# A change to a kernel

A Trainium2 kernel in Tile. Each change is traced through the code before it is run; then its result is given, and at the end why.

## The inputs

From the reference program:

~~~python
D_MODEL = 2048
BATCH = 1
SEQ = 256
DEPTH = 2
N_EVEN = (DEPTH + 1) // 2
N_ODD = DEPTH // 2
NORM_EPS = 1e-6
ATTN_GROUPS = ((128, 1), (512, 4), (2048, 16))
ATTN_HEADS_PER_GROUP = 8
ATTN_HEAD_DIM = 64
ATTN_BLOCK = 128
ATTN_GROUP_WIDTH = ATTN_HEADS_PER_GROUP * ATTN_HEAD_DIM
ATTN_QKV_WIDTH = 3 * len(ATTN_GROUPS) * ATTN_GROUP_WIDTH
ATTN_OUT_WIDTH = ATTN_GROUP_WIDTH
POOL_WINDOWS = (2, 4, 8, 16)
POOL_GROUP_WIDTH = D_MODEL // 16
POOL_WIDTH = len(POOL_WINDOWS) * POOL_GROUP_WIDTH
EVEN_IN_WIDTH = ATTN_QKV_WIDTH + POOL_WIDTH
EVEN_OUT_WIDTH = ATTN_OUT_WIDTH + POOL_WIDTH
SSM_EXPAND = 2
SSM_D_INNER = SSM_EXPAND * D_MODEL
SSM_HEAD_DIM = 64
SSM_HEADS = SSM_D_INNER // SSM_HEAD_DIM
SSM_GROUPS = 8
SSM_STATE = 128
SSM_CONV = 4
SSM_CHUNK = 128
SSM_CONV_DIM = SSM_D_INNER + 2 * SSM_GROUPS * SSM_STATE
SSM_IN_WIDTH = SSM_D_INNER + SSM_CONV_DIM + SSM_HEADS
FFN_HIDDEN = 4 * D_MODEL
kernel_name = "hybrid_dilated_attn_pool_ssd_adaln"
def setup_inputs(seed: int = 0) -> dict:
    key = jax.random.key(seed)
    ks = jax.random.split(key, 24)
    f32 = jnp.float32
    nrm = lambda k, shape, scale: jax.random.normal(k, shape, f32) * scale
    D = D_MODEL
    dt0 = jnp.exp(jax.random.uniform(ks[16], (N_ODD, SSM_HEADS), f32, minval=math.log(1e-3), maxval=math.log(1e-1)))
    return {
        "x": nrm(ks[0], (BATCH, SEQ, D), 1.0),
        "c": nrm(ks[1], (BATCH, D), 1.0),
        "ada_w": nrm(ks[2], (DEPTH, D, 6 * D), 0.5 * D ** -0.5),
        "ada_b": nrm(ks[3], (DEPTH, 6 * D), 0.02),
        "norm_mix": 1.0 + nrm(ks[4], (DEPTH, D), 0.02),
        "norm_ffn": 1.0 + nrm(ks[5], (DEPTH, D), 0.02),
        "ffn_w1": nrm(ks[6], (DEPTH, D, FFN_HIDDEN), D ** -0.5),
        "ffn_w2": nrm(ks[7], (DEPTH, FFN_HIDDEN, D), FFN_HIDDEN ** -0.5),
        "even_w_in": nrm(ks[8], (N_EVEN, D, EVEN_IN_WIDTH), D ** -0.5),
        "pool_w": nrm(ks[9], (N_EVEN, len(POOL_WINDOWS), POOL_GROUP_WIDTH, POOL_GROUP_WIDTH), POOL_GROUP_WIDTH ** -0.5),
        "pool_scale": 1.0 + nrm(ks[10], (N_EVEN, POOL_WIDTH), 0.02),
        "even_w_out": nrm(ks[11], (N_EVEN, EVEN_OUT_WIDTH, D), EVEN_OUT_WIDTH ** -0.5),
        "ssm_w_in": nrm(ks[12], (N_ODD, D, SSM_IN_WIDTH), D ** -0.5),
        "ssm_conv_w": nrm(ks[13], (N_ODD, SSM_CONV, SSM_CONV_DIM), SSM_CONV ** -0.5),
        "ssm_conv_b": nrm(ks[14], (N_ODD, SSM_CONV_DIM), 0.02),
        "ssm_dt_bias": dt0 + jnp.log(-jnp.expm1(-dt0)),
        "ssm_a_log": jnp.log(jax.random.uniform(ks[15], (N_ODD, SSM_HEADS), f32, minval=1.0, maxval=16.0)),
        "ssm_d": 1.0 + nrm(ks[17], (N_ODD, SSM_HEADS), 0.02),
        "ssm_norm": 1.0 + nrm(ks[18], (N_ODD, SSM_D_INNER), 0.02),
        "ssm_w_out": nrm(ks[19], (N_ODD, SSM_D_INNER, D), SSM_D_INNER ** -0.5),
        "final_norm": 1.0 + nrm(ks[20], (D,), 0.02),
    }
def setup_inputs(seed=0):
    import zlib
    import numpy as np
    out = dict(_drawn_inputs(seed))
    spreads = {}
    factors = {'norm_mix': 6.122,
     'norm_ffn': 4.403,
     'pool_scale': 8.0,
     'ssm_conv_b': 64.0,
     'ssm_d': 64.0,
     'ssm_norm': 64.0,
     'final_norm': 8.182}
    for name, (base, spread) in spreads.items():
        noise = np.random.default_rng([zlib.crc32(name.encode()), seed]).standard_normal(out[name].shape)
        drawn = base * np.exp(spread * noise) if base else spread * noise
        out[name] = __import__('jax').numpy.asarray(drawn.astype(out[name].dtype))
    for name, factor in factors.items():
        out[name] = (out[name] * factor).astype(out[name].dtype)
    return out
~~~

## The kernel

This version passes the check below. Parts that the changes do not touch are left out, as marked.

~~~python
from contextlib import ExitStack
import concourse.bass as bass
import concourse.tile as tile
from concourse import mybir
from concourse.masks import make_identity
from concourse._compat import with_exitstack
F32 = mybir.dt.float32
F32R = mybir.dt.float32r
AF = mybir.ActivationFunctionType
ALU = mybir.AluOpType
PSUM = bass.MemoryType.PSUM
DRAM = bass.MemoryType.DRAM
P = 128
T = 256
D = 2048
KT = D // P
EPS = 1e-6
GROUPS = 8
BOOST = 0
WINDOWS = (2, 4, 8, 16)
C_NMIX, C_NFFN, C_FIN, C_ADAB = 0, 32, 64, 80
C_PSCALE = C_ADAB + 192
C_CW = C_PSCALE + 4
C_CB = C_CW + 192
C_SNORM = C_CB + 48
C_DTB = C_SNORM + 32
C_ALOG = C_DTB + 1
C_SKIP = C_ALOG + 64
C_ALL = C_SKIP + 64
@with_exitstack
def trunk(ctx, tc, xT, cb, adaT, par, m0, m1, tri_in, icnt, pw_in,
          wvu, wqk, wo, sdt, sx, sz_in, swo, w1, w1w, w2, out, stop=None):
    nc = tc.nc
    V, S, G, PE, SP = nc.vector, nc.scalar, nc.gpsimd, nc.tensor, nc.sync
    const = ctx.enter_context(tc.tile_pool(name="const", bufs=1))
    wp = ctx.enter_context(tc.tile_pool(name="weights", bufs=4))
    tp = ctx.enter_context(tc.tile_pool(name="temps", bufs=2))
    sp = ctx.enter_context(tc.tile_pool(name="small", bufs=4))
    accp = ctx.enter_context(tc.tile_pool(name="accp", bufs=5, space=PSUM))
    misc = ctx.enter_context(tc.tile_pool(name="miscp", bufs=3, space=PSUM))
    dram = ctx.enter_context(tc.tile_pool(name="scratch", bufs=1, space=DRAM))
    ones = const.tile([P, P], F32, name="ones")
    V.memset(ones, 1.0)
    x = [const.tile([P, 4, T], F32, name=f"x{i}") for i in range(4)]
    crow = wp.tile([P, D], F32, name="raw")
# ... lines 46 to 48 left out
    prm = const.tile([P, C_ALL], F32, name="prm")
    SP.dma_start(prm, par)
    cond = const.tile([P, D], F32, name="cond")
    for j in range(4):
        ps = misc.tile([P, 512], F32, name="mp")
        PE.matmul(ps, ones[0:1, :], crow[0:1, j * 512:(j + 1) * 512], start=True, stop=True)
        S.activation(cond[:, j * 512:(j + 1) * 512], ps, AF.Silu)
    tri = const.tile([P, P], F32, name="tri")
    SP.dma_start(tri, tri_in)
    ident = const.tile([P, P], F32, name="ident")
    make_identity(nc, ident)
    mhalf = const.tile([P, 2], F32, name="mhalf")
    V.memset(mhalf, -0.5)
    def xk(kt):
        return x[kt // 4][:, kt % 4, :]
    def pcol(c, n=1):
        return prm[:, c:c + n]
    SH1, SC1, G1, SH2, SC2, G2 = range(6)
    acc_ada = [const.tile([P, 96], F32, name=f"ada{l}") for l in range(2)]
    mod = [[const.tile([P, KT], F32, name=f"mod{l}_{i}") for i in range(6)] for l in range(2)]
    def ada_tile(l, i, kt):
        raw = wp.tile([P, D], F32, name="raw")
        SP.dma_start(raw, adaT[l, i * KT + kt])
        V.scalar_tensor_tensor(raw, raw, 1.0, cond, op0=ALU.mult, op1=ALU.mult,
                               accum_out=acc_ada[l][:, i * KT + kt:i * KT + kt + 1])
    def ada_finish(l, i, k0, n):
        src = acc_ada[l][:, i * KT + k0:i * KT + k0 + n]
        bias = pcol(C_ADAB + l * 96 + i * KT + k0, n)
        dst = mod[l][i][:, k0:k0 + n]
        if i in (SC1, SC2):
            tmp = sp.tile([P, 4], F32, name="adatmp")
            V.scalar_tensor_tensor(tmp[:, 0:n], src, 1.0, bias, op0=ALU.add, op1=ALU.add)
            V.tensor_tensor(dst, tmp[:, 0:n], pcol((C_NMIX if i == SC1 else C_NFFN) + l * KT + k0, n), op=ALU.mult)
        else:
            V.tensor_tensor(dst, src, bias, op=ALU.add)
    def ada_jobs(l, kinds, n=4):
        jobs = []
        for k0 in range(0, KT, n):
            for kt in range(k0, k0 + n):
                for i in kinds:
                    jobs.append((l, i, kt, n if kt == k0 + n - 1 else 0))
        return jobs
    def ada_run(job):
        l, i, kt, n = job
        ada_tile(l, i, kt)
        if n:
            ada_finish(l, i, kt + 1 - n, n)
    class Feed:
        def __init__(self, jobs, slots):
            self.jobs, self.rate, self.credit = list(jobs), len(jobs) / slots, 0.0
        def tick(self):
            self.credit += self.rate
            while self.jobs and self.credit >= 1.0 - 1e-9:
                self.credit -= 1.0
                ada_run(self.jobs.pop(0))
        def drain(self, cond=lambda job: True):
            while self.jobs and cond(self.jobs[0]):
                ada_run(self.jobs.pop(0))
    feed = [Feed([], 1)]
    def load(ap, nk, width, pool=None):
        with tc.high_priority(BOOST):
            parts = load_parts(ap, nk, width, pool or wp)
        feed[0].tick()
        return parts
    def load_parts(ap, nk, width, pool):
        raw = pool.tile([P, D], F32, name="raw")
        SP.dma_start(raw[:, 0:nk * width], ap)
        parts = []
        half = max(nk // 2, 1)
        if nk == 1:
            width //= 2
        for s in range(2):
            src = raw[:, s * half * width:(s + 1) * half * width]
            hi = pool.tile([P, D // 2], F32R, name="hi")
            lo = pool.tile([P, D // 2], F32R, name="lo")
            hv, lv = hi[:, 0:half * width], lo[:, 0:half * width]
            S.activation(hv, src, AF.Copy)
            V.tensor_tensor(lv, src, hv.bitcast(F32), op=ALU.subtract)
            parts.append((hv.rearrange("p (k w) -> p k w", k=half), lv.rearrange("p (k w) -> p k w", k=half), half))
        return parts
    def mm(acc, hi, lo, r, first, last, one=False, skip=False):
        if one:
            PE.matmul(acc, hi, r[:, 0:T], start=first, stop=False, skip_group_check=skip)
            PE.matmul(acc, hi, r[:, T:2 * T], start=False, stop=False, skip_group_check=skip)
            PE.matmul(acc, lo, r[:, 0:T], start=False, stop=last, skip_group_check=skip)
        else:
            PE.matmul(acc, hi, r, start=first, stop=False)
            PE.matmul(acc[:, T:2 * T], lo, r[:, 0:T], start=False, stop=last)
    def gemm_ws(aps, rhs, width, kouter=False, one=False):
        nt = width // P
        acc = [accp.tile([P, 512], F32, name="acc") for _ in range(nt)]
        if one:
            acc = [a[:, 0:T] for a in acc]
        kt = 0
        total = sum(n for _, n in aps)
        for ap, nk in aps:
            for hi, lo, n in load(ap, nk, width):
                order = [(t, j) for j in range(n) for t in range(nt)] if kouter else [(t, j) for t in range(nt) for j in range(n)]
                for t, j in order:
                    k = kt + j
                    ts = slice(t * P, (t + 1) * P)
                    mm(acc[t], hi[:, j, ts], lo[:, j, ts], rhs(k), k == 0, k == total - 1, one)
                kt += n
        return acc
    def gemm_xs(aps, lhs, width):
        acc = [accp.tile([P, 512], F32, name="acc") for _ in range(2)]
        kt = 0
        total = sum(n for _, n in aps)
        for ap, nk in aps:
# ... lines 158 to 166 left out
        return acc
    def chunks(ap, n=4):
        return [(ap[c], n) for c in range(ap.shape[0])]
    def evac(ps, dst, parts=P):
        corr = tp.tile([P, T], F32, name="corr")
        S.activation(corr[0:parts], ps[0:parts, T:2 * T], AF.Copy)
        V.tensor_tensor(dst, ps[0:parts, 0:T], corr[0:parts], op=ALU.add)
    ssum = [None]
    late = []
    def add_square(kt, is_late=False):
        if is_late:
            sq = tp.tile([P, T], F32, name="sql", tag=("ht", "hf")[len(late) % 2])
            S.activation(sq, xk(kt), AF.Square)
            late.append(sq)
        elif ssum[0] is None:
            ssum[0] = tp.tile([P, T], F32, name="ssum", tag="ssum", bufs=1)
            S.activation(ssum[0], xk(kt), AF.Square)
        else:
            sq = tp.tile([P, T], F32, name="sq", bufs=1)
            S.activation(sq, xk(kt), AF.Square)
            V.tensor_tensor(ssum[0], ssum[0], sq, op=ALU.add)
    def rms():
        ps = misc.tile([P, 512], F32, name="mp")
        parts = [ssum[0]] + late
        for i, src in enumerate(parts):
# ... lines 192 to 196 left out
        ms = sp.tile([P, 2], F32, name="ms")
        V.tensor_scalar(ms, ps[:, 0:2], 1.0 / D, EPS, op0=ALU.mult, op1=ALU.add)
        r = sp.tile([P, 2], F32, name="r")
        G.tensor_tensor(r, ms, mhalf, op=ALU.pow)
        psr = misc.tile([P, 512], F32, name="mp")
# ... lines 202 to 204 left out
    class Hidden:
        def __init__(self, l, a, b, keep=False):
            self.l, self.a, self.b = l, a, b
            psr = rms()
            if keep:
                self.r = tp.tile([P, T], F32, name="rkeep", tag="ssum", bufs=1)
                S.activation(self.r, psr[:, 0:T], AF.Copy)
            else:
                self.r = psr[:, 0:T]
            self.h = [const.tile([P, 4, 2 * T], F32R, name=f"h{i}") for i in range(4)]
        def scaled(self, kt, t):
            V.tensor_tensor(t, xk(kt), self.r, op=ALU.mult)
            return t
        def make(self, kt, t=None):
            hf = tp.tile([P, T], F32, name="hf", tag="hf")
            hv = self(kt)
            sc, bi = mod[self.l][self.a][:, kt:kt + 1], mod[self.l][self.b][:, kt:kt + 1]
            if t is None:
                t = self.scaled(kt, tp.tile([P, T], F32, name="ht", tag="ht"))
                V.tensor_scalar(hf, t, sc, bi, op0=ALU.mult, op1=ALU.add)
                S.activation(hv[:, 0:T], hf, AF.Copy)
            else:
                S.activation(hv[:, 0:T], t, AF.Identity, bias=bi, scale=sc)
                S.activation(hf, t, AF.Identity, bias=bi, scale=sc)
            V.tensor_tensor(hv[:, T:2 * T], hf, hv[:, 0:T].bitcast(F32), op=ALU.subtract)
        def make_all(self):
            for kt in range(KT):
                self.make(kt)
            return self
        def __call__(self, kt):
            return self.h[kt // 4][:, kt % 4, :]
    def residual(ps, l, g, mt, one):
        gc = mod[l][g][:, mt:mt + 1]
        if not one:
            V.scalar_tensor_tensor(xk(mt), ps[:, T:2 * T], gc, xk(mt), op0=ALU.mult, op1=ALU.add)
        V.scalar_tensor_tensor(xk(mt), ps[:, 0:T], gc, xk(mt), op0=ALU.mult, op1=ALU.add)
    def up_wide(h, jobs):
        with tc.tile_pool(name="sweep1", bufs=4) as fp:
            acc = [accp.tile([P, 512], F32, name="acc") for _ in range(5)] + [misc.tile([P, 512], F32, name="mp") for _ in range(3)]
            for kt in range(KT):
                while jobs and jobs[0][2] <= kt:
                    ada_run(jobs.pop(0))
                h.make(kt)
                n = 0
                for hi, lo, _ in load(w1w[kt], 1, D, fp):
                    for j in range(8):
                        ts = slice(j * P, (j + 1) * P)
                        mm(acc[n // 2][:, (n % 2) * T:(n % 2 + 1) * T], hi[:, 0, ts], lo[:, 0, ts], h(kt),
                           kt == 0 and n % 2 == 0, kt == KT - 1, True, True)
                        n += 1
        return acc
    def mlp(l, wide=()):
        h = Hidden(l, SC2, SH2, keep=bool(wide))
        wacc = up_wide(h, list(wide)) if wide else None
        with tc.tile_pool(name=f"mlp{l}", bufs=2) as mp:
            ym = [mp.tile([P, 4, T], F32, name=f"ym{i}", bufs=1) for i in range(4)]
            hid = {}
            def new_hid(q, b):
                hid[q, b] = mp.tile([P, 4, 2 * T], F32R, name="hid", bufs=5)
                return hid[q, b]
            def squared_relu(src, ht, t, n):
                hi, lo = ht[:, t:t + n, 0:T], ht[:, t:t + n, T:2 * T]
                rl = mp.tile([P, n, T], F32, name="rl")
                S.activation(rl, src, AF.Relu)
                S.activation(hi, rl, AF.Square)
                r2 = mp.tile([P, n, T], F32, name="r2")
                S.activation(r2, rl, AF.Square)
                V.tensor_tensor(lo, r2, hi.bitcast(F32), op=ALU.subtract)
            def up(q, b, kouter=False):
                acc = gemm_ws(chunks(w1[l, q * 4 + b]), h, 512, kouter=kouter)
                ht = new_hid(q, b)
                for t in range(4):
                    z = mp.tile([P, 1, T], F32, name="z")
                    evac(acc[t], z[:, 0, :])
                    squared_relu(z, ht, t, 1)
            def down(q, b):
                one = q == 3 and b == 3
                acc = gemm_ws(chunks(w2[l, q, b]), lambda k: hid[q, k // 4][:, k % 4, :], 512, one=one)
                for t in range(4):
                    mt = b * 4 + t
                    yv = ym[b][:, t, :]
                    if q == 0:
                        evac(acc[t], yv)
                        continue
                    if q == 1:
                        V.scalar_tensor_tensor(xk(mt), yv, mod[l][G2][:, mt:mt + 1], xk(mt), op0=ALU.mult, op1=ALU.add)
                    residual(acc[t], l, G2, mt, one)
                    if q == 3:
                        add_square(mt, one)
            if wide:
                for b in range(4):
                    ht = new_hid(0, b)
                    for t in (0, 2):
                        squared_relu(wacc[b * 2 + t // 2].rearrange("p (n t) -> p n t", n=2), ht, t, 2)
                up(1, 0)
            else:
                h.make_all()
                for b in range(4):
                    up(0, b, kouter=(b == 0))
            for q in range(4):
                if q == 1:
                    feed[0].drain(lambda job: job[0] == l)
                for b in range(4):
                    down(q, b)
                if q < 3:
                    for b in range(1 if wide and q == 0 else 0, 4):
                        up(q + 1, b)
            feed[0].drain()
    def mixer0(jobs2):
        h = Hidden(0, SC1, SH1, keep=True)
        with tc.tile_pool(name="sweep0", bufs=3) as fp:
            vacc = [[(accp.tile([P, 512], F32, name="acc") if g * 2 + c < 5 else misc.tile([P, 512], F32, name="mp"))
                     for c in range(2)] for g in range(3)]
            uacc = [misc.tile([P, 512], F32, name="mp") for _ in range(2)]
            jobs = ada_jobs(0, (SC1, SH1), 1)
            xr = fp.tile([P, KT, T], F32, name="xr", bufs=1)
            for kt in range(KT):
                h.scaled(kt, xr[:, kt, :])
            for kt in range(KT):
                ada_run(jobs.pop(0))
                ada_run(jobs.pop(0))
                h.make(kt, xr[:, kt, :])
                parts = load(wvu[kt], 1, D, fp)
                r = h(kt)
                for blk in range(4):
                    hi, lo, _ = parts[blk // 2]
                    cs = slice((blk % 2) * 512, (blk % 2 + 1) * 512)
                    hi, lo = hi[:, 0, cs], lo[:, 0, cs]
                    if blk < 3:
                        for c in range(2):
                            ah, al = r[:, c * P:(c + 1) * P], r[:, T + c * P:T + (c + 1) * P]
                            PE.matmul(vacc[blk][c], ah, hi, start=(kt == 0), stop=False)
                            PE.matmul(vacc[blk][c], ah, lo, start=False, stop=False)
                            PE.matmul(vacc[blk][c], al, hi, start=False, stop=(kt == KT - 1))
                    else:
                        for t in range(4):
                            ts = slice(t * P, (t + 1) * P)
                            mm(uacc[t // 2][:, (t % 2) * T:(t % 2 + 1) * T], hi[:, ts], lo[:, ts], r,
                               kt == 0 and t % 2 == 0, kt == KT - 1, True, True)
        with tc.tile_pool(name="mix0", bufs=2) as mp:
            mask0 = mp.tile([P, 384], F32, name="mask0", bufs=1)
            mask1 = mp.tile([P, 768], F32, name="mask1", bufs=1)
            SP.dma_start(mask0, m0)
            SP.dma_start(mask1, m1)
            inv = mp.tile([P, 4, 16], F32, name="inv", bufs=1)
            SP.dma_start(inv, icnt)
            pw = mp.tile([P, 4, P], F32, name="pw", bufs=1)
            SP.dma_start(pw, pw_in)
            cat_a = mp.tile([P, 4, 2 * T], F32R, name="cat_a", bufs=1)
            cat_p = mp.tile([P, 4, 2 * T], F32R, name="cat_p", bufs=1)
            vt = []
            for g in range(3):
                row = []
                for c in range(2):
                    v = mp.tile([P, 512], F32, name=f"v{g}{c}", bufs=1)
                    S.activation(v, vacc[g][c], AF.Copy)
                    row.append(v)
                vt.append(row)
            for gi in range(4):
                u = mp.tile([P, 16 + T], F32, name="u")
                G.memset(u[:, 0:16], 0.0)
                S.activation(u[:, 16:], uacc[gi // 2][:, (gi % 2) * T:(gi % 2 + 1) * T], AF.Copy)
                s = u
                for j in range(gi + 1):
                    n = mp.tile([P, 16 + T], F32, name="win")
                    if j < gi:
                        G.memset(n[:, 0:16], 0.0)
                    V.tensor_tensor(n[:, 16:], s[:, 16:], s[:, 16 - (1 << j):16 + T - (1 << j)], op=ALU.add)
                    s = n
                d = mp.tile([P, T], F32, name="dif")
                V.scalar_tensor_tensor(d, s[:, 16:], 1.0 / WINDOWS[gi], u[:, 16:], op0=ALU.mult, op1=ALU.subtract)
                f = mp.tile([P, 16], F32, name="fix")
                V.tensor_tensor(f, s[:, 16:32], inv[:, gi, :], op=ALU.mult)
                V.tensor_tensor(d[:, 0:16], f, u[:, 16:32], op=ALU.subtract)
                ps = misc.tile([P, 512], F32, name="mp")
                PE.matmul(ps[:, 0:T], pw[:, gi, :], d, start=True, stop=True)
                scol = pcol(C_PSCALE + gi)
                S.activation(cat_p[:, gi, 0:T], ps[:, 0:T], AF.Copy, scale=scol)
                V.scalar_tensor_tensor(cat_p[:, gi, T:2 * T], ps[:, 0:T], scol, cat_p[:, gi, 0:T].bitcast(F32),
                                       op0=ALU.mult, op1=ALU.subtract)
            def head(pr, par, qk):
                hd = 2 * pr + par
                sl = slice(par * 64, par * 64 + 64)
                s0 = mp.tile([P, 384], F32, name="s0")
                s1 = mp.tile([P, 768], F32, name="s1")
                mx = mp.tile([P, 4], F32, name="mx")
                nb = mp.tile([P, 2], F32, name="nb")
                den = mp.tile([P, 2], F32, name="den")
                rden = mp.tile([P, 2], F32, name="rden")
                ps = misc.tile([P, 512], F32, name="mp")
                for g in range(3):
                    PE.matmul(ps[:, g * P:(g + 1) * P], qk[g][0][sl, 0:P], qk[g][1][sl, 0:P], start=True, stop=True)
                V.tensor_tensor_reduce(s0, ps[:, 0:384], mask0, scale=1.0, scalar=-3e38, op0=ALU.add, op1=ALU.max, accum_out=mx[:, 0:1])
                ps = misc.tile([P, 512], F32, name="mp")
                for g in range(2):
                    PE.matmul(ps[:, g * T:(g + 1) * T], qk[g][0][sl, P:T], qk[g][1][sl, :], start=True, stop=True)
                V.tensor_tensor_reduce(s1[:, 0:512], ps, mask1[:, 0:512], scale=1.0, scalar=-3e38, op0=ALU.add, op1=ALU.max, accum_out=mx[:, 1:2])
                ps = misc.tile([P, 512], F32, name="mp")
                PE.matmul(ps[:, 0:T], qk[2][0][sl, P:T], qk[2][1][sl, :], start=True, stop=True)
                V.tensor_tensor_reduce(s1[:, 512:768], ps[:, 0:T], mask1[:, 512:768], scale=1.0, scalar=-3e38, op0=ALU.add, op1=ALU.max, accum_out=mx[:, 2:3])
                V.tensor_scalar(nb[:, 0:1], mx[:, 0:1], -0.125, None, op0=ALU.mult)
                V.tensor_scalar(nb[:, 1:2], mx[:, 1:2], mx[:, 2:3], -0.125, op0=ALU.max, op1=ALU.mult)
                S.activation(s0, s0, AF.Exp, bias=nb[:, 0:1], scale=0.125, accum_out=den[:, 0:1])
                S.activation(s1, s1, AF.Exp, bias=nb[:, 1:2], scale=0.125, accum_out=den[:, 1:2])
                V.reciprocal(rden, den)
                S.activation(s0, s0, AF.Copy, scale=rden[:, 0:1])
                S.activation(s1, s1, AF.Copy, scale=rden[:, 1:2])
                pt = mp.tile([P, 9 * P], F32, name="pt")
                src = []
                for g in range(3):
                    src.append(s0[:, g * P:(g + 1) * P])
                    src.append(s1[:, g * T:g * T + P])
                for g in range(3):
                    src.append(s1[:, g * T + P:(g + 1) * T])
                for i0, i1 in ((0, 4), (4, 8), (8, 9)):
                    ps = misc.tile([P, 512], F32, name="mp")
                    for i in range(i0, i1):
                        PE.transpose(ps[:, (i - i0) * P:(i - i0 + 1) * P], src[i], ident)
                    w = (i1 - i0) * P
                    S.activation(pt[:, i0 * P:i1 * P], ps[:, 0:w], AF.Copy)
                o = misc.tile([P, 512], F32, name="mp")
                hs = slice(hd * 64, hd * 64 + 64)
                for g in range(3):
                    PE.matmul(o[sl, 0:T], vt[g][0][:, hs], pt[:, g * T:(g + 1) * T], start=(g == 0), stop=False)
                    PE.matmul(o[sl, P:T], vt[g][1][:, hs], pt[:, (6 + g) * P:(7 + g) * P], start=False, stop=(g == 2))
                S.activation(cat_a[sl, pr, 0:T], o[sl, 0:T], AF.Copy)
                V.tensor_tensor(cat_a[sl, pr, T:2 * T], o[sl, 0:T], cat_a[sl, pr, 0:T].bitcast(F32), op=ALU.subtract)
            feed[0] = Feed(jobs2, 31)
            tiles = []
            for b in range(6):
                acc = gemm_ws(chunks(wqk[b]), h, 512, one=True)
                for t in range(4):
                    q = mp.tile([P, T], F32, name="qk", bufs=9)
                    S.activation(q, acc[t], AF.Copy)
                    tiles.append(q)
                while len(tiles) >= 6:
                    six, tiles = tiles[:6], tiles[6:]
                    qk = [(six[0], six[1]), (six[2], six[3]), (six[4], six[5])]
                    for par in range(2):
                        head(pair[0], par, qk)
                    pair[0] += 1
            order = [(cat_p, 1), (cat_a, 0)]
            for b in range(4):
                acc = gemm_ws([(wo[b, i], 4) for _, i in order], lambda k: order[k // 4][0][:, k % 4, :], 512, one=True)
                if b == 3:
                    feed[0].drain()
                for t in range(4):
                    residual(acc[t], 0, G1, b * 4 + t, True)
                    add_square(b * 4 + t, b == 3)
    pair = [0]
    def mixer1():
        h = Hidden(1, SC1, SH1).make_all()
        with tc.tile_pool(name="mix1", bufs=2) as mp:
            acc = gemm_ws64(sdt, h)
            H = 64
            def t64(name, tag, bufs):
                return mp.tile([P, T], F32, name=name, tag=tag, bufs=bufs)[0:H]
            v, s, s2, po = (t64(n, "bc", 4) for n in ("dt_v", "dt_s", "dt_s2", "dt_po"))
            av, e, aT = (t64(n, "xs", 5) for n in ("dt_av", "dt_e", "aT"))
            corr = tp.tile([P, T], F32, name="corr")
# ... lines 465 to 478 left out
            ea = mp.tile([P, H], F32, name="ea", bufs=1)
            S.activation(ea, pcol(C_ALOG, H), AF.Exp)
            dtok, atok = [], []
            wend = mp.tile([P, H], F32, name="wend", bufs=1)
            expa = mp.tile([P, H], F32, name="expa", bufs=1)
            for c in range(2):
                ps = misc.tile([P, 512], F32, name="mp")
                PE.transpose(ps[:, 0:H], v[:, c * P:(c + 1) * P], ident[0:H, 0:H])
                dk = mp.tile([P, H], F32, name=f"dtok{c}", bufs=1)
                S.activation(dk, ps[:, 0:H], AF.Copy)
                da = mp.tile([P, H], F32, name="da")
                V.scalar_tensor_tensor(da, dk, -1.0, ea, op0=ALU.mult, op1=ALU.mult)
                ps = misc.tile([P, 512], F32, name="mp")
# ... lines 492 to 495 left out
                ak = mp.tile([P, H], F32, name=f"atok{c}", bufs=1)
# ... lines 497 to 506 left out
            a_dr = dram.tile([H, T], F32, name="a_dr")
            S.dma_start(a_dr, aT)
            def conv_silu(ps, ch, dst):
                xp = mp.tile([P, 3 + T], F32, name="xp")
                G.memset(xp[:, 0:3], 0.0)
                S.activation(xp[:, 3:], ps, AF.Copy)
                cv = mp.tile([P, T], F32, name="cv")
                S.activation(cv, xp[:, 0:T], AF.Identity, bias=pcol(C_CB + ch), scale=pcol(C_CW + ch))
                for j in range(1, 4):
                    V.scalar_tensor_tensor(cv, xp[:, j:j + T], pcol(C_CW + j * 48 + ch), cv, op0=ALU.mult, op1=ALU.add)
                S.activation(dst, cv, AF.Silu)
            def b8(ap):
                return ap.unsqueeze(2).to_broadcast([P, 8, 64])
            def v8(ap):
                return ap.rearrange("p (h e) -> p h e", h=8)
            yn = {}
            def group(g):
                bt = mp.tile([P, T], F32, name="bc", tag="bc", bufs=4)
                ct = mp.tile([P, T], F32, name="bc", tag="bc", bufs=4)
                xs = [mp.tile([P, T], F32, name="xs", tag="xs", bufs=5) for _ in range(4)]
                hs = slice(g * 8, g * 8 + 8)
                em = []
                for c in range(2):
                    a = mp.tile([P, 8, P], F32, name="em", bufs=3)
# ... lines 531 to 539 left out
                ps = misc.tile([P, 512], F32, name="mp")
                for c in range(2):
                    PE.matmul(ps[:, c * P:(c + 1) * P], bt[:, c * P:(c + 1) * P], ct[:, c * P:(c + 1) * P], start=True, stop=True)
                cbm = mp.tile([P, 2, P], F32, name="cbm")
# ... lines 544 to 546 left out
                ps = misc.tile([P, 512], F32, name="mp")
                PE.transpose(ps[:, 0:P], bt[:, 0:P], ident)
                btok = mp.tile([P, P], F32, name="btok")
# ... lines 550 to 554 left out
                xe = mp.tile([P, 512], F32, name="xe", bufs=1)
                for c in range(2):
                    ps = misc.tile([P, 512], F32, name="mp")
                    for t in range(4):
                        PE.transpose(ps[:, t * P:(t + 1) * P], xs[t][:, c * P:(c + 1) * P], ident)
                    a = mp.tile([P, 512], F32, name="xdt")
# ... lines 561 to 563 left out
                    d = mp.tile([P, 512], F32, name="xd")
# ... lines 565 to 567 left out
                ps = misc.tile([P, 512], F32, name="mp")
                PE.matmul(ps, btok, xe, start=True, stop=True)
                hin = mp.tile([P, 512], F32, name="hin", bufs=1)
                S.activation(hin, ps, AF.Copy)
                yd = xd
                for c in range(2):
                    ps = misc.tile([P, 512], F32, name="mp")
# ... lines 575 to 577 left out
                ps = misc.tile([P, 512], F32, name="mp")
                PE.matmul(ps, ct[:, P:T], hin, start=True, stop=True)
                yo = mp.tile([P, 512], F32, name="yo", bufs=1)
# ... lines 581 to 583 left out
                if g == GROUPS - 1:
                    ynt = const.tile([P, 4, 2 * T], F32R, name="h0")
                else:
                    ynt = mp.tile([P, 4, 2 * T], F32R, name="yn", bufs=3)
                yn[g] = ynt
                ss = sp.tile([P, 2], F32, name="ss")
                for c in range(2):
                    sz = mp.tile([P, 512], F32, name="sz")
# ... lines 592 to 594 left out
                ms = sp.tile([P, 2], F32, name="ms")
                V.tensor_scalar(ms, ss, 1.0 / 512, EPS, op0=ALU.mult, op1=ALU.add)
                r = sp.tile([P, 2], F32, name="r")
# ... lines 598 to 600 left out
                for t in range(4):
                    ps = misc.tile([P, 512], F32, name="mp")
                    for c in range(2):
                        PE.transpose(ps[:, c * P:(c + 1) * P], yd[c][:, t * P:(t + 1) * P], ident)
                    scol = pcol(C_SNORM + g * 4 + t)
                    S.activation(ynt[:, t, 0:T], ps[:, 0:T], AF.Copy, scale=scol)
                    V.scalar_tensor_tensor(ynt[:, t, T:2 * T], ps[:, 0:T], scol, ynt[:, t, 0:T].bitcast(F32), op0=ALU.mult, op1=ALU.subtract)
            def w_out(j):
                for b in range(4):
                    acc = gemm_ws([(swo[j, b, i], 4) for i in range(2)], lambda k: yn[2 * j + k // 4][:, k % 4, :], 512, one=True)
                    if j == 3 and b == 3:
                        feed[0].drain()
                    for t in range(4):
                        residual(acc[t], 1, G1, b * 4 + t, True)
                        if j == 3:
                            add_square(b * 4 + t, b == 3)
            for step in (0, 1, 2, "o0", 3, 4, "o1", 5, 6, 7, "o2", "o3"):
                if isinstance(step, int):
                    group(step)
                else:
                    w_out(int(step[1]))
    def gemm_ws64(ap, h):
        acc = accp.tile([P, 512], F32, name="acc")
        parts = load(ap, KT, 64)
        k = 0
        for hi, lo, n in parts:
            for j in range(n):
                r = h(k)
                PE.matmul(acc[0:64], hi[:, j, :], r, start=(k == 0), stop=False)
                PE.matmul(acc[0:64, T:2 * T], lo[:, j, :], r[:, 0:T], start=False, stop=(k == KT - 1))
                k += 1
        return acc
    for kt in range(KT):
        add_square(kt)
    jobs = ada_jobs(0, (SC2, SH2), 1)
    early = 20
    feed[0] = Feed([], 1)
    mixer0(ada_jobs(0, (G1,)) + jobs[:early])
    if stop != "mixer0":
        feed[0] = Feed(ada_jobs(0, (G2,)) + ada_jobs(1, (SC1, SH1)), 124)
        mlp(0, jobs[early:])
        if stop != "mlp0":
            feed[0] = Feed(ada_jobs(1, (G1,)) + ada_jobs(1, (SC2, SH2)), 124)
            mixer1()
            if stop != "mixer1":
                feed[0] = Feed(ada_jobs(1, (G2,)), 40)
                mlp(1)
    psr = rms()
    with tc.tile_pool(name="fin", bufs=2) as fp:
        for i in range(8):
            o = fp.tile([P, 2, T], F32, name="o", bufs=4)
            for j in range(2):
                kt = i * 2 + j
                V.scalar_tensor_tensor(o[:, j, :], xk(kt), pcol(C_FIN + kt), psr[:, 0:T], op0=ALU.mult, op1=ALU.mult)
            SP.dma_start(out[:, i * 2:(i + 1) * 2, :], o)
def layout(inputs):
    import numpy as np
    a = {k: np.asarray(v) for k, v in inputs.items()}
    f32 = np.float32
    def cols(v):
        v = v.reshape(-1)
        return v.reshape(-1, P).T
    def blocks(w, order=None, width=512, nk=4):
        if order is not None:
            w = w[:, order]
        k, n = w.shape
        w = w.reshape(k // (P * nk), nk, P, n // width, width)
        return np.ascontiguousarray(w.transpose(3, 0, 2, 1, 4)).reshape(n // width, k // (P * nk), P, nk * width)
# ... lines 669 to 672 left out
    par = np.zeros((P, C_ALL), f32)
# ... lines 674 to 687 left out
    for q0, nk in ((0, P), (P, T)):
        dist = (q0 + t)[:, None] - np.arange(nk)[None, :]
        ok = [(dist >= 0) & (dist <= 128), (dist >= 0) & (dist % 4 == 0), (dist >= 0) & (dist % 16 == 0)]
        masks.append(np.where(np.concatenate(ok, axis=1), 0.0, -1e30).astype(f32))
    r["m0"], r["m1"] = masks
    r["tri"] = (t[:, None] <= t[None, :]).astype(f32)
    ic = np.stack([1.0 / np.minimum(np.arange(16) + 1, w) for w in WINDOWS]).astype(f32)
    r["icnt"] = np.ascontiguousarray(np.broadcast_to(ic[None], (P, 4, 16)))
    r["pw"] = np.ascontiguousarray(a["pool_w"][0].transpose(1, 0, 2))
    w = a["even_w_in"][0]
    qkv = w[:, :4608].reshape(D, 3, 3, 4, P)
    r["wvu"] = np.ascontiguousarray(w[:, 3072:]).reshape(KT, P, D)
    r["wqk"] = blocks(np.ascontiguousarray(qkv[:, 0:2].transpose(0, 3, 2, 1, 4)).reshape(D, 3072))
    r["wo"] = blocks(a["even_w_out"][0])
    w = a["ssm_w_in"][0]
    r["sz"] = blocks(w[:, 0:4096])
    r["sdt"] = np.ascontiguousarray(w[:, 10240:].reshape(KT, P, 64).transpose(1, 0, 2)).reshape(P, KT * 64)
    xw = w[:, 4096:8192].reshape(D, 8, 512)
    bw = w[:, 8192:9216].reshape(D, 8, P)
    cw = w[:, 9216:10240].reshape(D, 8, P)
    bcx = np.concatenate([bw, cw, xw], axis=2).reshape(D, 8 * 768)
    r["sx"] = blocks(bcx, width=384).reshape(8, 2, 4, P, 4 * 384)
    r["swo"] = np.stack([blocks(m) for m in a["ssm_w_out"][0].reshape(4, 1024, D)])
    r["w1"] = np.stack([blocks(m) for m in a["ffn_w1"]])
    r["w1w"] = np.ascontiguousarray(a["ffn_w1"][0][:, 0:D]).reshape(KT, P, D)
    r["w2"] = np.stack([np.stack([blocks(m) for m in l.reshape(4, D, D)]) for l in a["ffn_w2"]])
    return r
_INS = ["xT", "cb", "adaT", "par", "m0", "m1", "tri", "icnt", "pw", "wvu", "wqk", "wo", "sdt", "sx", "sz", "swo", "w1", "w1w", "w2"]
def kernel(**inputs):
    import numpy as np
    import concourse.bacc as bacc
    from concourse.bass_utils import run_bass_kernel_spmd
    ins = layout(inputs)
    nc = bacc.Bacc("TRN2", target_bir_lowering=False, num_devices=1)
    arrays, args = {}, []
    for name in _INS:
        arr = np.ascontiguousarray(ins[name])
        arrays[f"in_{name}_dram"] = arr
        args.append(nc.dram_tensor(f"in_{name}_dram", arr.shape, mybir.dt.from_np(arr.dtype), kind="ExternalInput").ap())
    out = nc.dram_tensor("out_0_dram", (P, KT, T), F32, kind="ExternalOutput").ap()
    with tile.TileContext(nc) as tc:
        trunk(tc, *args, out)
    r = run_bass_kernel_spmd(nc, [arrays], core_ids=[0])
    y = r.results[0]["out_0_dram"]
    return np.ascontiguousarray(y.transpose(1, 0, 2).reshape(D, T).T)[None]
~~~

## The check

Each version is built for the chip and then run in the instruction-level simulator with its race detector on. The run must end, and the outputs must be finite and agree with the reference within bounds. A version can fail by a data race, a semaphore race, a deadlock, NaN or inf, wrong values, a read of memory that it has not written, or a refusal by the build. The simulator fills memory that was never written with NaN and refuses most reads of bytes that still belong to an earlier tile. Tile gives a tile its slot at its first write; tiles of one tag take their slots in the order in which the code first writes them, while other ready work may be reordered; a deadlock over slots is found when the kernel is built.

## Change 1, to the kernel above

~~~diff
--- before.py
+++ after.py
@@ -17,6 +17,7 @@
 EPS = 1e-6
 GROUPS = 8
 BOOST = 0
+EARLY = 20
 WINDOWS = (2, 4, 8, 16)
 C_NMIX, C_NFFN, C_FIN, C_ADAB = 0, 32, 64, 80
 C_PSCALE = C_ADAB + 192
@@ -29,7 +30,7 @@
 C_ALL = C_SKIP + 64
 @with_exitstack
 def trunk(ctx, tc, xT, cb, adaT, par, m0, m1, tri_in, icnt, pw_in,
-          wvu, wqk, wo, sdt, sx, sz_in, swo, w1, w1w, w2, out, stop=None):
+          wvq, wu, wqk, wo, sdt, sx, sz_in, swo, w1, w1w, w2, out, stop=None):
     nc = tc.nc
     V, S, G, PE, SP = nc.vector, nc.scalar, nc.gpsimd, nc.tensor, nc.sync
     const = ctx.enter_context(tc.tile_pool(name="const", bufs=1))
@@ -105,27 +106,26 @@
             while self.jobs and cond(self.jobs[0]):
                 ada_run(self.jobs.pop(0))
     feed = [Feed([], 1)]
-    def load(ap, nk, width, pool=None):
-        with tc.high_priority(BOOST):
-            parts = load_parts(ap, nk, width, pool or wp)
+    boost = [0]
+    def load(ap, nk, width):
+        with tc.high_priority(boost[0]):
+            raw = wp.tile([P, D], F32, name="raw")
+            SP.dma_start(raw[:, 0:nk * width], ap)
+            half = nk // 2
+            parts = [split(wp, raw[:, s * half * width:(s + 1) * half * width], half) for s in range(2)]
         feed[0].tick()
         return parts
-    def load_parts(ap, nk, width, pool):
-        raw = pool.tile([P, D], F32, name="raw")
-        SP.dma_start(raw[:, 0:nk * width], ap)
-        parts = []
-        half = max(nk // 2, 1)
-        if nk == 1:
-            width //= 2
-        for s in range(2):
-            src = raw[:, s * half * width:(s + 1) * half * width]
-            hi = pool.tile([P, D // 2], F32R, name="hi")
-            lo = pool.tile([P, D // 2], F32R, name="lo")
-            hv, lv = hi[:, 0:half * width], lo[:, 0:half * width]
-            S.activation(hv, src, AF.Copy)
-            V.tensor_tensor(lv, src, hv.bitcast(F32), op=ALU.subtract)
-            parts.append((hv.rearrange("p (k w) -> p k w", k=half), lv.rearrange("p (k w) -> p k w", k=half), half))
-        return parts
+    def split(pool, src, rows):
+        n = src.shape[1]
+        hi = pool.tile([P, D // 2], F32R, name="hi")[:, 0:n]
+        lo = pool.tile([P, D // 2], F32R, name="lo")[:, 0:n]
+        S.activation(hi, src, AF.Copy)
+        V.tensor_tensor(lo, src, hi.bitcast(F32), op=ALU.subtract)
+        return hi.rearrange("p (k w) -> p k w", k=rows), lo.rearrange("p (k w) -> p k w", k=rows), rows
+    def load_row(ap, pool):
+        raw = pool.tile([P, D // 2], F32, name="rawh")
+        SP.dma_start(raw, ap)
+        return split(pool, raw, 1)
     def mm(acc, hi, lo, r, first, last, one=False, skip=False):
         if one:
             PE.matmul(acc, hi, r[:, 0:T], start=first, stop=False, skip_group_check=skip)
@@ -242,16 +242,17 @@
         with tc.tile_pool(name="sweep1", bufs=4) as fp:
             acc = [accp.tile([P, 512], F32, name="acc") for _ in range(5)] + [misc.tile([P, 512], F32, name="mp") for _ in range(3)]
             for kt in range(KT):
-                while jobs and jobs[0][2] <= kt:
-                    ada_run(jobs.pop(0))
-                h.make(kt)
-                n = 0
-                for hi, lo, _ in load(w1w[kt], 1, D, fp):
+                for half in range(2):
+                    if half == 0:
+                        h.make(kt)
+                    elif jobs:
+                        ada_run(jobs.pop(0))
+                    hi, lo, _ = load_row(w1w[kt, :, half * 1024:(half + 1) * 1024], fp)
                     for j in range(8):
+                        n = half * 8 + j
                         ts = slice(j * P, (j + 1) * P)
                         mm(acc[n // 2][:, (n % 2) * T:(n % 2 + 1) * T], hi[:, 0, ts], lo[:, 0, ts], h(kt),
                            kt == 0 and n % 2 == 0, kt == KT - 1, True, True)
-                        n += 1
         return acc
     def mlp(l, wide=()):
         h = Hidden(l, SC2, SH2, keep=bool(wide))
@@ -310,48 +311,58 @@
                     for b in range(1 if wide and q == 0 else 0, 4):
                         up(q + 1, b)
             feed[0].drain()
-    def mixer0(jobs2):
+    @with_exitstack
+    def mixer0(ctx0, jobs2):
         h = Hidden(0, SC1, SH1, keep=True)
-        with tc.tile_pool(name="sweep0", bufs=3) as fp:
+        maskp = ctx0.enter_context(tc.tile_pool(name="maskp", bufs=1, side="right"))
+        mask0 = maskp.tile([P, 384], F32, name="mask0")
+        mask1 = maskp.tile([P, 768], F32, name="mask1")
+        inv = maskp.tile([P, 4, 16], F32, name="inv")
+        pw = maskp.tile([P, 4, P], F32, name="pw")
+        with tc.tile_pool(name="sweep0", bufs=4) as fp:
             vacc = [[(accp.tile([P, 512], F32, name="acc") if g * 2 + c < 5 else misc.tile([P, 512], F32, name="mp"))
                      for c in range(2)] for g in range(3)]
-            uacc = [misc.tile([P, 512], F32, name="mp") for _ in range(2)]
+            qacc = [misc.tile([P, 512], F32, name="mp") for _ in range(2)]
             jobs = ada_jobs(0, (SC1, SH1), 1)
             xr = fp.tile([P, KT, T], F32, name="xr", bufs=1)
             for kt in range(KT):
                 h.scaled(kt, xr[:, kt, :])
-            for kt in range(KT):
-                ada_run(jobs.pop(0))
-                ada_run(jobs.pop(0))
-                h.make(kt, xr[:, kt, :])
-                parts = load(wvu[kt], 1, D, fp)
+            def half_row(kt, half):
+                hi, lo, _ = load_row(wvq[kt, :, half * 1024:(half + 1) * 1024], fp)
                 r = h(kt)
-                for blk in range(4):
-                    hi, lo, _ = parts[blk // 2]
+                for blk in (half * 2, half * 2 + 1):
                     cs = slice((blk % 2) * 512, (blk % 2 + 1) * 512)
-                    hi, lo = hi[:, 0, cs], lo[:, 0, cs]
+                    bh, bl = hi[:, 0, cs], lo[:, 0, cs]
                     if blk < 3:
                         for c in range(2):
                             ah, al = r[:, c * P:(c + 1) * P], r[:, T + c * P:T + (c + 1) * P]
-                            PE.matmul(vacc[blk][c], ah, hi, start=(kt == 0), stop=False)
-                            PE.matmul(vacc[blk][c], ah, lo, start=False, stop=False)
-                            PE.matmul(vacc[blk][c], al, hi, start=False, stop=(kt == KT - 1))
+                            PE.matmul(vacc[blk][c], ah, bh, start=(kt == 0), stop=False)
+                            PE.matmul(vacc[blk][c], ah, bl, start=False, stop=False)
+                            PE.matmul(vacc[blk][c], al, bh, start=False, stop=(kt == KT - 1))
                     else:
                         for t in range(4):
                             ts = slice(t * P, (t + 1) * P)
-                            mm(uacc[t // 2][:, (t % 2) * T:(t % 2 + 1) * T], hi[:, ts], lo[:, ts], r,
+                            mm(qacc[t // 2][:, (t % 2) * T:(t % 2 + 1) * T], bh[:, ts], bl[:, ts], r,
                                kt == 0 and t % 2 == 0, kt == KT - 1, True, True)
+            for kt in range(KT):
+                ada_run(jobs.pop(0))
+                if kt:
+                    half_row(kt - 1, 1)
+                ada_run(jobs.pop(0))
+                h.make(kt, xr[:, kt, :])
+                half_row(kt, 0)
+            half_row(KT - 1, 1)
         with tc.tile_pool(name="mix0", bufs=2) as mp:
-            mask0 = mp.tile([P, 384], F32, name="mask0", bufs=1)
-            mask1 = mp.tile([P, 768], F32, name="mask1", bufs=1)
             SP.dma_start(mask0, m0)
             SP.dma_start(mask1, m1)
-            inv = mp.tile([P, 4, 16], F32, name="inv", bufs=1)
             SP.dma_start(inv, icnt)
-            pw = mp.tile([P, 4, P], F32, name="pw", bufs=1)
             SP.dma_start(pw, pw_in)
-            cat_a = mp.tile([P, 4, 2 * T], F32R, name="cat_a", bufs=1)
-            cat_p = mp.tile([P, 4, 2 * T], F32R, name="cat_p", bufs=1)
+            catp = ctx0.enter_context(tc.tile_pool(name="catp", bufs=1, side="right"))
+            cat_a = catp.tile([P, 4, 2 * T], F32R, name="cat_a")
+            cat_p = catp.tile([P, 4, 2 * T], F32R, name="cat_p")
+            wins = [mp.tile([P, 16 + T], F32, name=f"win{i}", bufs=1) for i in range(6)]
+            for w in wins:
+                G.memset(w[:, 0:16], 0.0)
             vt = []
             for g in range(3):
                 row = []
@@ -360,28 +371,6 @@
                     S.activation(v, vacc[g][c], AF.Copy)
                     row.append(v)
                 vt.append(row)
-            for gi in range(4):
-                u = mp.tile([P, 16 + T], F32, name="u")
-                G.memset(u[:, 0:16], 0.0)
-                S.activation(u[:, 16:], uacc[gi // 2][:, (gi % 2) * T:(gi % 2 + 1) * T], AF.Copy)
-                s = u
-                for j in range(gi + 1):
-                    n = mp.tile([P, 16 + T], F32, name="win")
-                    if j < gi:
-                        G.memset(n[:, 0:16], 0.0)
-                    V.tensor_tensor(n[:, 16:], s[:, 16:], s[:, 16 - (1 << j):16 + T - (1 << j)], op=ALU.add)
-                    s = n
-                d = mp.tile([P, T], F32, name="dif")
-                V.scalar_tensor_tensor(d, s[:, 16:], 1.0 / WINDOWS[gi], u[:, 16:], op0=ALU.mult, op1=ALU.subtract)
-                f = mp.tile([P, 16], F32, name="fix")
-                V.tensor_tensor(f, s[:, 16:32], inv[:, gi, :], op=ALU.mult)
-                V.tensor_tensor(d[:, 0:16], f, u[:, 16:32], op=ALU.subtract)
-                ps = misc.tile([P, 512], F32, name="mp")
-                PE.matmul(ps[:, 0:T], pw[:, gi, :], d, start=True, stop=True)
-                scol = pcol(C_PSCALE + gi)
-                S.activation(cat_p[:, gi, 0:T], ps[:, 0:T], AF.Copy, scale=scol)
-                V.scalar_tensor_tensor(cat_p[:, gi, T:2 * T], ps[:, 0:T], scol, cat_p[:, gi, 0:T].bitcast(F32),
-                                       op0=ALU.mult, op1=ALU.subtract)
             def head(pr, par, qk):
                 hd = 2 * pr + par
                 sl = slice(par * 64, par * 64 + 64)
@@ -432,25 +421,57 @@
             feed[0] = Feed(jobs2, 31)
             tiles = []
             for b in range(6):
-                acc = gemm_ws(chunks(wqk[b]), h, 512, one=True)
+                if b:
+                    acc = gemm_ws(chunks(wqk[b - 1]), h, 512, one=True)
+                else:
+                    acc = [qacc[t // 2][:, (t % 2) * T:(t % 2 + 1) * T] for t in range(4)]
                 for t in range(4):
                     q = mp.tile([P, T], F32, name="qk", bufs=9)
                     S.activation(q, acc[t], AF.Copy)
                     tiles.append(q)
                 while len(tiles) >= 6:
                     six, tiles = tiles[:6], tiles[6:]
-                    qk = [(six[0], six[1]), (six[2], six[3]), (six[4], six[5])]
                     for par in range(2):
-                        head(pair[0], par, qk)
+                        head(pair[0], par, [(six[0], six[1]), (six[2], six[3]), (six[4], six[5])])
                     pair[0] += 1
-            order = [(cat_p, 1), (cat_a, 0)]
-            for b in range(4):
-                acc = gemm_ws([(wo[b, i], 4) for _, i in order], lambda k: order[k // 4][0][:, k % 4, :], 512, one=True)
-                if b == 3:
-                    feed[0].drain()
-                for t in range(4):
-                    residual(acc[t], 0, G1, b * 4 + t, True)
-                    add_square(b * 4 + t, b == 3)
+            acc = gemm_ws(chunks(wu), h, 512, one=True)
+            for gi in range(4):
+                u = wins[gi]
+                S.activation(u[:, 16:], acc[gi], AF.Copy)
+                s = u
+                for j in range(gi + 1):
+                    n = wins[4 + j % 2]
+                    V.tensor_tensor(n[:, 16:], s[:, 16:], s[:, 16 - (1 << j):16 + T - (1 << j)], op=ALU.add)
+                    s = n
+                d = mp.tile([P, T], F32, name="dif")
+                V.scalar_tensor_tensor(d, s[:, 16:], 1.0 / WINDOWS[gi], u[:, 16:], op0=ALU.mult, op1=ALU.subtract)
+                f = mp.tile([P, 16], F32, name="fix")
+                V.tensor_tensor(f, s[:, 16:32], inv[:, gi, :], op=ALU.mult)
+                V.tensor_tensor(d[:, 0:16], f, u[:, 16:32], op=ALU.subtract)
+                ps = misc.tile([P, 512], F32, name="mp")
+                PE.matmul(ps[:, 0:T], pw[:, gi, :], d, start=True, stop=True)
+                scol = pcol(C_PSCALE + gi)
+                S.activation(cat_p[:, gi, 0:T], ps[:, 0:T], AF.Copy, scale=scol)
+                V.scalar_tensor_tensor(cat_p[:, gi, T:2 * T], ps[:, 0:T], scol, cat_p[:, gi, 0:T].bitcast(F32),
+                                       op0=ALU.mult, op1=ALU.subtract)
+            for b0 in (0, 2):
+                acc = [accp.tile([P, 512], F32, name="acc") for _ in range(5)] + [misc.tile([P, 512], F32, name="mp") for _ in range(3)]
+                for i, cat in enumerate((cat_a, cat_p)):
+                    for b in (b0, b0 + 1):
+                        if i and b == 3:
+                            feed[0].drain()
+                        kt = 0
+                        for hi, lo, n in load(wo[b, i], 4, 512):
+                            for t in range(4):
+                                for j in range(n):
+                                    ts = slice(t * P, (t + 1) * P)
+                                    mm(acc[(b - b0) * 4 + t][:, 0:T], hi[:, j, ts], lo[:, j, ts], cat[:, kt + j, :],
+                                       i == 0 and kt + j == 0, i == 1 and kt + j == 3, True)
+                            kt += n
+                        if i:
+                            for t in range(4):
+                                residual(acc[(b - b0) * 4 + t], 0, G1, b * 4 + t, True)
+                                add_square(b * 4 + t, b == 3)
     pair = [0]
     def mixer1():
         h = Hidden(1, SC1, SH1).make_all()
@@ -633,15 +654,17 @@
     for kt in range(KT):
         add_square(kt)
     jobs = ada_jobs(0, (SC2, SH2), 1)
-    early = 20
+    early = EARLY
     feed[0] = Feed([], 1)
     mixer0(ada_jobs(0, (G1,)) + jobs[:early])
     if stop != "mixer0":
-        feed[0] = Feed(ada_jobs(0, (G2,)) + ada_jobs(1, (SC1, SH1)), 124)
+        feed[0] = Feed(ada_jobs(0, (G2,)) + ada_jobs(1, (SC1, SH1)), 96)
         mlp(0, jobs[early:])
         if stop != "mlp0":
             feed[0] = Feed(ada_jobs(1, (G1,)) + ada_jobs(1, (SC2, SH2)), 124)
+            boost[0] = BOOST
             mixer1()
+            boost[0] = 0
             if stop != "mixer1":
                 feed[0] = Feed(ada_jobs(1, (G2,)), 40)
                 mlp(1)
@@ -696,8 +719,10 @@
     r["pw"] = np.ascontiguousarray(a["pool_w"][0].transpose(1, 0, 2))
     w = a["even_w_in"][0]
     qkv = w[:, :4608].reshape(D, 3, 3, 4, P)
-    r["wvu"] = np.ascontiguousarray(w[:, 3072:]).reshape(KT, P, D)
-    r["wqk"] = blocks(np.ascontiguousarray(qkv[:, 0:2].transpose(0, 3, 2, 1, 4)).reshape(D, 3072))
+    qk = np.ascontiguousarray(qkv[:, 0:2].transpose(0, 3, 2, 1, 4)).reshape(D, 3072)
+    r["wvq"] = np.concatenate([w[:, 3072:4608], qk[:, 0:512]], axis=1).reshape(KT, P, D)
+    r["wqk"] = blocks(qk[:, 512:])
+    r["wu"] = blocks(w[:, 4608:])[0]
     r["wo"] = blocks(a["even_w_out"][0])
     w = a["ssm_w_in"][0]
     r["sz"] = blocks(w[:, 0:4096])
@@ -712,7 +737,7 @@
     r["w1w"] = np.ascontiguousarray(a["ffn_w1"][0][:, 0:D]).reshape(KT, P, D)
     r["w2"] = np.stack([np.stack([blocks(m) for m in l.reshape(4, D, D)]) for l in a["ffn_w2"]])
     return r
-_INS = ["xT", "cb", "adaT", "par", "m0", "m1", "tri", "icnt", "pw", "wvu", "wqk", "wo", "sdt", "sx", "sz", "swo", "w1", "w1w", "w2"]
+_INS = ["xT", "cb", "adaT", "par", "m0", "m1", "tri", "icnt", "pw", "wvq", "wu", "wqk", "wo", "sdt", "sx", "sz", "swo", "w1", "w1w", "w2"]
 def kernel(**inputs):
     import numpy as np
     import concourse.bacc as bacc
~~~

### Trace

1. Hunks in order.
- `EARLY = 20`; `trunk` takes `wvq, wu` in place of `wvu`.
- `load` always uses `wp`. `split` makes `hi`/`lo`. `load_row` takes a 1024-column half row (`rawh`) and does not tick.
- `up_wide`: two half rows per `kt`, one ada job at `half == 1`.
- `mixer0`: exit stack, `maskp` and `catp` on the right side, sweep bufs 3 to 4, and `qacc` holds q/k block 0 where `uacc` held the pool columns. Row halves are staggered.
- Six `win` tiles replace `u`/`win`; pooling moves behind the heads and is fed by `gemm_ws(chunks(wu))`.
- `wo` runs as two sweeps over eight PSUM tiles.
- Feed slots go 124 to 96; `boost` is set around `mixer1`.
- `layout` and `_INS` gain `wvq` and `wu`.

2. Inputs. `wvq` concatenates `w[:, 3072:4608]` (1536 columns) and `qk[:, 0:512]`, giving 2048, so the reshape to (16, 128, 2048) fits. `wqk` is `blocks(qk[:, 512:])`: 2560 columns, 5 blocks, read as `wqk[b - 1]` for b = 1..5, indices 0..4. `wu` is `blocks(w[:, 4608:])[0]`: 512 columns, shape (4, 128, 2048), so `chunks(wu)` yields four loads of nk = 4. `_INS` and the parameter list both read pw, wvq, wu, wqk, wo. Names and shapes line up.

3. `split`. For nk = 4, width = 512: `half` = 2, each source is 1024 wide, and `rows` = 2 gives w = 512. For `load(ap, KT, 64)`: half = 8, source 512, w = 64. For a half row: n = 1024, rows = 1. The written range of `hi` equals the range read, and `hi.bitcast(F32)` acts on the sliced view as `hv` did. Does any printed caller still pass a pool or nk = 1? Both sweeps now call `load_row`. The body of `gemm_xs` is left out in part and is not guessed at.

4. `up_wide` jobs. `jobs[early:]` holds indices 20..31, that is kt 10..15 as SC2, SH2 pairs. Iteration kt runs job 20 + kt after `h.make(kt)`. Could `h.make(K)` read a `mod` column not yet written? It needs jobs 2K and 2K + 1. K = 10 needs 20 and 21, run at iterations 0 and 1. K = 13 needs 26 and 27, run at 6 and 7. K = 15 needs 30 and 31, run at 10 and 11. All come before. Columns 0..9 come from `jobs[:20]`, all run by the time of the `feed[0].drain()` of `mixer0`. Thus every column is written first.

5. `up_wide` banks. half 0 covers n = 0..7, tiles acc[0..3]; half 1 covers n = 8..15, tiles acc[4..7]. The weight column is half·1024 + j·128 = n·128. At kt = 0 the even n carries `start`, clearing the bank's bits, and the odd n follows without it and overwrites. The Trainium skill, in its PSUM page, gives exactly this idiom for two groups with disjoint columns in one bank. The pairing is right.

6. `mixer0` sweep. kt = 0: job SC1/0, job SH1/0, `h.make(0)`, `half_row(0, 0)`. kt = 1: SC1/1, `half_row(0, 1)`, SH1/1, `h.make(1)`, `half_row(1, 0)`. kt = 15 ends with `half_row(15, 0)`, then `half_row(KT - 1, 1)`. Both jobs precede each make; the 32 jobs are consumed by 2 × 16 pops. Each row's two halves are issued, and blk 2 and 3 slice columns 0:512 and 512:1024 of half 1. Block 3 is therefore `qk[:, 0:512]`, and qacc quarter t holds its 128-column tile t, matching `acc[t]` at `b == 0`. `start` and `stop` remain at kt 0 and 15 for every tile.

7. PSUM slots. The sweep holds five `acc` and three `mp` tiles. Next, `vacc` is copied to `v` and the `qacc` quarters to `qk` tiles, all ahead of the first `gemm_ws` and the first `head`. The `qk` tag has 9 slots: after b = 1 eight tiles exist, six are consumed, two remain; b = 2 brings six, all consumed. No wait runs from an earlier first write to a later release.

8. `wo` sweeps. b0 = 0 takes acc[0..4] from accp and acc[5..7] from misc. First writes at i = 0: b = 0 uses acc[0..3], b = 1 uses acc[4..7], in tag order. Could the pooling `ps` tiles be starved of misc by the three held tiles? They are written earlier in the code and released by the `cat_p` instructions, so the held tiles queue behind them. Nothing inside the `wo` loop asks for another `mp` tile: ada jobs, `residual` and `add_square` are SBUF work. b0 = 2 reuses the banks after `residual` has read them.
The flags: `start` at i = 0, kt + j = 0; `stop` at i = 1, kt + j = 3; one bank per tile. `wo[b, 0]` meets `cat_a` and `wo[b, 1]` meets `cat_p`, as in the old `order`. Only columns 0:T are written and only those are read with `one=True`.

9. Feed counts. `mixer0` has 16 + 20 = 36 jobs over 31 slots. Loads before the drain: 20 (wqk) + 4 (wu) + 4 + 2 + 1 = 31. G1's sixteen jobs finish by tick 14, long before the first `residual`. For `mlp(0)`: 48 jobs, rate 0.5; `drain(lambda job: job[0] == l)` at q = 1 secures G2, and the closing drain secures layer 1's SC1 and SH1.

10. Late squares. The b = 3 `sql` tiles take `ht` and `hf`, two slots each, four tiles. Does anything use these tags before `rms()` reads them? The drain precedes them and no `h.make` comes in between; b = 2 runs before b = 3. The new `ssum` tile waits on `rkeep`, last read by `h.scaled` in the sweep. The lines of `rms` that consume and reset the lists are partly left out.

11. Window tiles. `G.memset(w[:, 0:16], 0.0)` runs once for each; every later write is `[:, 16:]`, so the zeros survive. gi = 3: j = 0 reads wins[3] and writes 4; j = 1 reads 4 writes 5; j = 2 reads 5 writes 4; j = 3 reads 4 from column 8 and writes 5. Source and target always differ. The next gi's rewrite of wins[4] follows its readers on VectorE, and Tile orders the pair. `inv`, `pw` and the masks are loaded by DMA before use.

12. SBUF. Fixed: const 63132 (h 32768, x 16384, cond 8192, prm 2708, the rest 3080), wp 65536, tp 8192: 136860 plus small tiles. sweep0: 3 × 16384 + 16384 (xr) = 65536; maskp 1536 + 3072 + 256 + 2048 = 6912; sum 72448. The limit of about 208 KiB leaves about 76,000, so sweep0 clears it by about 3,500, less `sp`'s few hundred bytes. As a cross-check, the printed `mix1` tiles alone sum to 74008 and fit the unchanged code. mix0: wins 6528, v 12288, s0 and s1 9216, pt 9216, qk 9216, dif and fix 2176, small 256, catp 16384, maskp 6912: 72192. Both stay below `mix1`.

13. Pool lifetimes. `catp` opens inside `mix0` yet closes after it; it sits on the other side, and there the order maskp, catp unwinds last-in first-out. `catp` may overlap bytes of the closed sweep0, whose last readers Tile must order before the first `cat_a` write. `side="right"` and the inner `with_exitstack` rest on the builder; the call `mixer0(...)` omits the stack just as `trunk(tc, ...)` does.

14. Weighing. No fault was found. The riskiest new access is `h.make(kt)` in `up_wide`, now reading modulation columns with a job run only once per row; `ada_run(jobs.pop(0))` at `half == 1` stays ahead, since job 2K + 1 is done by iteration 2K − 19 < K for K from 10 to 15. Remaining risk lies in the right-side pools and the tight sweep0 space. The forecast is that the version would pass.

Verdict before the run: it passes the check (chance of passing: 86 in 100).

### Result

The version passed the check.

## Why change 1 passed

A near version read memory that it had not written, or went out of bounds:

~~~text
RuntimeError: Attempt to read data for sbuf tensor mod0_3_116 (id: 22) accessed memory that's uninitialized
~~~

From that version to this one (the hunks that bear on the fault; 5 others are left out):

~~~diff
--- before.py
+++ after.py
@@ -18,5 +18,5 @@
 GROUPS = 8
 BOOST = 0
-EARLY = 16
+EARLY = 20
 WINDOWS = (2, 4, 8, 16)
 C_NMIX, C_NFFN, C_FIN, C_ADAB = 0, 32, 64, 80
~~~

The place most exposed is `up_wide`. The earlier kernel ran `while jobs and jobs[0][2] <= kt` before `h.make(kt)`, so any tail of `jobs` was safe. Now each row makes first and then runs a single job at `half == 1`; only the length of the list handed over protects the read.

`jobs` alternates SC2 and SH2, so `h.make(K)` reads columns written by jobs 2K and 2K + 1. With `jobs[early:]`, job 2K + 1 runs in iteration 2K + 1 − early, which must be below K. `EARLY = 20` gives 2K − 19: K = 15 has job 31 in iteration 11. The first twenty jobs have all run by the time of the `feed[0].drain()` in `mixer0`.

The near version had `EARLY = 16`. There job 31 runs in iteration 15, after `h.make(15)` in the same iteration; rows 8 to 14 are in time. Job 31 is SH2, index 3 of layer 0, and the message names `mod0_3_116`, that is `mod[0][3]`, as uninitialized; by the code the column is 15. Program order decides it, a rule read from the code: Tile has no earlier write to order a read behind. The blamed lines stand in the passing version too, protected by the value 20. No values other than 16 and 20 are shown run; by the inequality 17 is the least.

On a chip. No chip run of this version is shown, and a pass in the simulator leaves that open.

The trace in hindsight. The forecast was right. Step 4 decided it: it asked whether `h.make(K)` could read an unwritten `mod` column and placed jobs 20, 21, 26, 27, 30 and 31 by hand, and step 14 gave the bound 2K − 19 < K. Both recount correctly, and the near version's message falls on that very access. Step 7 is loose where `b = 2` "brings six": it brings four tiles, which makes six. Step 8 is wrong to call `residual` SBUF work, since it reads its accumulator in PSUM, but it asks for no new `mp` tile. The space sums of step 12 recount to 72448, 72192 and 74008. The pass settles the doubts of steps 12 and 13 for the build: the sweep fits and the right-side pools are accepted. Steps 3 and 10 left `gemm_xs` and `rms` open because lines are left out; step 13 leaned on unseen builder behaviour.

To carry over. When a loop that ran producers until they caught up is changed to run one producer per trip after the consumer, compute for the last row in which trip its final producer runs, using the actual starting offset.
